# A change to a kernel

A Trainium2 kernel in Tile. Each change is traced through the code before it is run; then its result is given, and at the end why.

## The inputs

From the reference program:

~~~python
D_MODEL = 1024
BATCH = 1
SEQ = 256
DEPTH = 1
CHUNK = 64
M_HEADS = 4
M_HEAD_DIM = D_MODEL // M_HEADS
M_WIDTH = M_HEADS * M_HEAD_DIM
CONV_K = 4
SGU_BLOCK = 128
SGU_GROUPS = 4
SGU_WIDTH = D_MODEL
SGU_GROUP_DIM = SGU_WIDTH // SGU_GROUPS
D_FF = 2816
PROJ_SIZES = (M_WIDTH, M_WIDTH, M_WIDTH, M_WIDTH, M_HEADS, M_HEADS, 2 * SGU_WIDTH, D_MODEL, D_MODEL)
N_PROJ = 4 * M_WIDTH + 2 * M_HEADS + 2 * SGU_WIDTH + 2 * D_MODEL
RMS_EPS = 1e-6
LN_EPS = 1e-5
DEPTH_2 = 2
N_EVEN = (DEPTH_2 + 1) // 2
N_ODD = DEPTH_2 // 2
N_SUB = 3
FFN_RES = 0.5
D_FF_2 = ((8 * D_MODEL // 3 + 127) // 128) * 128
POOL_WINDOWS = (2, 4, 8, 16)
POOL_GROUPS = len(POOL_WINDOWS)
POOL_DIM = D_MODEL // 2
POOL_GROUP_DIM = POOL_DIM // POOL_GROUPS
D_SSM = D_MODEL
SSD_HEADDIM = 64
SSD_HEADS = D_SSM // SSD_HEADDIM
SSD_GROUPS = 2
D_STATE = 128
CONV_DIM = D_SSM + 2 * SSD_GROUPS * D_STATE
SSD_CHUNK = 128
IN_AB = POOL_DIM + D_SSM + CONV_DIM + SSD_HEADS
OUT_AB = POOL_DIM + D_SSM
def setup_inputs(seed=0):
    out = dict(first_inputs(seed))
    for name, value in second_inputs(seed + 1).items():
        if name != "x":
            out[name + "_2"] = value
    return out
def setup_inputs(seed=0):
    import zlib
    import numpy as np
    out = dict(_drawn_inputs(seed))
    spreads = {}
    factors = {'mlstm_conv_b': 8.0,
     'mlstm_b_igate': 8.0,
     'mlstm_head_norm_g': 4.352,
     'sgu_norm_g': 4.095,
     'sgu_norm_b': 8.0,
     'ffn2_norm_g': 3.075,
     'pool_scale_2': 7.122,
     'ssd_conv_b_2': 8.0,
     'ssd_d_2': 8.0,
     'ssd_norm_g_2': 4.354,
     'mla_q_norm_g_2': 8.0,
     'mla_kv_norm_g_2': 8.0}
    for name, (base, spread) in spreads.items():
        noise = np.random.default_rng([zlib.crc32(name.encode()), seed]).standard_normal(out[name].shape)
        drawn = base * np.exp(spread * noise) if base else spread * noise
        out[name] = __import__('jax').numpy.asarray(drawn.astype(out[name].dtype))
    for name, factor in factors.items():
        out[name] = (out[name] * factor).astype(out[name].dtype)
    return out
~~~

## The kernel

This version passes the check below. Parts that the changes do not touch are left out, as marked.

~~~python
from contextlib import ExitStack
import numpy as np
import concourse.bass as bass
import concourse.tile as tile
from concourse import mybir
F32 = mybir.dt.float32
F32R = mybir.dt.float32r
AF = mybir.ActivationFunctionType
ALU = mybir.AluOpType
PSUM = bass.MemoryType.PSUM
P = 128
D = 1024
# ... lines 13 to 28 stand in the diff
    def rows(c):
        return [("rows", wout, idx, k) for k in (2 * c, 2 * c + 1)]
    plan = []
    for c in range(NCH):
        plan += cols(c)
        if 0 < c < NCH - 2:
            plan += rows(c - 1)
    return plan + rows(NCH - 3) + rows(NCH - 2) + rows(NCH - 1)
# ... lines 37 to 41 left out
def _mix_plan():
# ... lines 43 to 53 left out
    return plan + [("rows", "w_mix_out", (0,), k) for k in range(8)]
def _ssd_plan():
    w = "ab_w_in_2"
    plan = _chunk(w, (0,), [(0, 512)])
    for c, tiles in enumerate(((8, 9, 10, 11, 0, 1, 2, 3), (4, 5, 6, 7))):
# ... lines 59 to 61 left out
    return plan + [("rows", "ab_w_out_2", (0,), k) for k in range(12)]
def _mla_plan():
# ... lines 64 to 74 left out
    return plan + [("rows", "mla_w_o_2", (0,), k) for k in range(8)]
STAGES = [
    ("ffn1", _ffn_plan("ffn1_w_in", "ffn1_w_out", (0,))),
# ... lines 78 to 88 left out
def _size(u):
    return D if u[0] == "rows" else u[5] * sum(b - a for a, b in u[3])
def _block(u, arrays):
    w = arrays[u[1]][u[2]]
    if u[0] == "rows":
        return w[u[3] * P:(u[3] + 1) * P]
    k, nk = u[4], u[5]
    rows = w[k * P:(k + nk) * P]
    cols = np.concatenate([rows[:, a:b] for a, b in u[3]], axis=1)
    return cols.reshape(nk, P, -1).transpose(1, 0, 2).reshape(P, -1)
# ... lines 99 to 101 left out
def pack_weights(units, arrays):
    total = sum(_size(u) for u in units) * P
    out = np.empty(total, np.float32)
    off = 0
    for grp in groups(len(units)):
        pair = [units[i] for i in grp]
        n = sum(_size(u) for u in pair)
        view = out[off:off + P * n].reshape(P, n)
# ... lines 110 to 115 left out
def pack_mod(a):
    return np.ascontiguousarray(
        a.reshape(2, D, 9, 8, P).transpose(0, 2, 3, 4, 1)).reshape(144, P, D)
def _pk(v):
    return np.ascontiguousarray(v.reshape(-1, P).T)
def _rep(v):
    return np.ascontiguousarray(np.broadcast_to(v.reshape(1, -1), (P, v.size)))
def _skinny(w):
    return np.ascontiguousarray(w.reshape(8, P, -1).transpose(1, 0, 2)).reshape(P, -1)
VEC = [
    ("g_ffn1", lambda a: _pk(a["ffn1_norm_g"]), 8),
# ... lines 127 to 130 left out
    ("mconv_w", lambda a: np.ascontiguousarray(
        a["mlstm_conv_w"][0].reshape(4, 16, P).transpose(2, 1, 0)).reshape(P, 64), 64),
    ("mconv_b", lambda a: _pk(a["mlstm_conv_b"]), 16),
    ("b_if", lambda a: np.concatenate([_rep(a["mlstm_b_igate"][0]), _rep(a["mlstm_b_fgate"][0])], axis=1), 8),
    ("b_s", lambda a: np.ascontiguousarray(a["sgu_b_s"][0].T), 4),
    ("w_if", lambda a: _skinny(a["w_mix_in"][0][:, MIX_IF:MIX_IF + 8]), 64),
    ("sconv_w", lambda a: np.ascontiguousarray(
        a["ssd_conv_w_2"][0].reshape(4, 12, P).transpose(2, 1, 0)).reshape(P, 48), 48),
# ... lines 139 to 148 left out
VOFF = {}
_o = 0
for _n, _f, _w in VEC:
    VOFF[_n] = (_o, _w)
    _o += _w
NVEC = _o
def pack_vec(a):
    return np.concatenate([f(a) for _, f, _ in VEC], axis=1)
def pack_rows(a):
    return np.stack([a["mlstm_head_norm_g"][0], a["sgu_norm_g"][0], a["sgu_norm_b"][0], a["final_norm_g"],
                     a["final_norm_g_2"], a["c_2"][0]])
def constants():
    ident = np.eye(P, dtype=np.float32)
    tri = np.triu(np.ones((P, P), np.float32))
    neg = np.triu(np.full((P, P), NEG, np.float32), 1)
    inv = (ROPE_THETA ** (-np.arange(0, 32, 2, dtype=np.float64) / 32)).astype(np.float32)
    band = np.zeros((P, 4, 3, P), np.float32)
    s = np.arange(S)[:, None]
    t = np.arange(S)[None, :]
    for g, win in enumerate((2, 4, 8, 16)):
        full = np.where((s <= t) & (s > t - win), 1.0 / np.minimum(t + 1.0, win), 0.0) - (s == t)
# ... lines 170 to 172 left out
    return ident, np.concatenate([tri, neg, _rep(inv)], axis=1), band.reshape(P, -1)
class Builder:
    RAW_BUFS = 3
    MAIN = 6
    LAG = 1
    LAGS = (2, 4, 5, 6)
    SLOTS = ((1, 1, 1, 2, 2),)
    AHEAD = 2
    NB = (7, 0, 6)
    PEND = 2
# ... lines 183 to 188 stand in the diff
    FFN_AT = (3, 2)
    SSD_HELD = 5
    SSD_FAST = 4
    SSD_GRANT = 2
    SSD_AT = {"d3": 4, "dec": 7, "pool": 4, "pool2": 6, "exp": (10, 11), "cb": 6, "mmul": (12, 14), "y1": (12, 19),
              "y2": (15, 20), "y3a": (13, 19), "y3b": (17, 21), "zpost": (18, 23), "ytr": (21, 26), "silu": 1, "xt": 3}
    def __init__(self, ctx, tc, aps, stages):
        self.tc, self.nc, self.ctx, self.aps = tc, tc.nc, ctx, aps
# ... lines 197 to 202 left out
        for gi, grp in enumerate(self.groups):
# ... lines 204 to 209 left out
        self.raws = {}
        self.next_raw = 0
        self.next_split = 0
        self.taken = 0
        self.freed = 0
        self.ready = {}
        self.where = {}
        self.main_free = self.MAIN
# ... lines 218 to 224 left out
        self.clock = 0
# ... lines 226 to 237 left out
        self.pend = None
        self.rstd = [None, None]
    def pool(self, name, bufs, space=None):
# ... lines 241 to 243 left out
    def slot(self, i, shape, dtype, name):
        return self.p_slot.tile(shape, dtype, tag="s%d" % i, name=name)
    def _load_raw(self):
        i = self.next_raw
        o, n = self.offs[i]
        t = self.p_raw.tile([P, 2 * D], F32, tag="raw", name="raw")
        self.nc.sync.dma_start(out=t[:, 0:n], in_=self.aps["wts"][o:o + P * n].rearrange("(p n) -> p n", p=P))
        self.raws[i] = t
        self.next_raw += 1
    def grant(self, slots):
        used = set(self.where.values()) | {w for _, w in self.recycle}
# ... lines 255 to 261 left out
    def _recycle(self, force=False):
        while self.recycle and (force or self.recycle[0][0] <= self.clock):
            w = self.recycle.pop(0)[1]
            if w is None:
                self.main_free += 1
            elif w in self.granted:
                self.extra_free.append(w)
    def _split_one(self):
        u = self.next_split
        gi, base, last = self.group_of[u]
        while self.next_raw <= gi:
            self._load_raw()
        n = _size(self.units[u])
        src = self.raws[gi][:, base:base + n]
        if self.main_free:
            self.main_free -= 1
            self.where[u] = None
            t = self.p_split.tile([P, 2, DP], F32R, tag="sp", name="sp")
        else:
            w = self.extra_free.pop(0)
            self.where[u] = w
            t = self.slot(w, [P, 2, DP], F32R, "sx") if w < 8 else None
        if t is None:
            hi, lo = (self.p_gate.tile([P, D], F32R, tag="gate", name="sg") for _ in range(2))
        else:
            a, b = SHIFT if self.units[u][0] == "cols" and self.units[u][5] == 8 else (0, 0)
            hi, lo = t[:, 0, a:a + D], t[:, 1, b:b + D]
        self.nc.scalar.activation(out=hi[:, 0:n], in_=src, func=AF.Copy)
        self.nc.vector.tensor_tensor(out=lo[:, 0:n], in0=src, in1=hi[:, 0:n], op=ALU.subtract)
        self.ready[u] = (hi, lo)
        self.next_split += 1
        if last:
            del self.raws[gi]
            while self.next_raw < len(self.offs) and len(self.raws) < self.RAW_BUFS:
                self._load_raw()
    def pump(self, most=99):
        while most and self.next_split < len(self.units) and (self.main_free or self.extra_free):
            self._split_one()
            most -= 1
    def take(self):
        u = self.taken
        while self.next_split <= u:
            if not (self.main_free or self.extra_free):
                self._recycle(True)
            self._split_one()
        self.taken += 1
        return self.ready.pop(u)
    def free(self):
        self.recycle.append((self.clock + self.LAG, self.where.pop(self.freed)))
        self.freed += 1
        self.tick()
    def tick(self):
        self.clock += 1
        self._recycle()
        if not self.paused:
            self.pump(1 if self.slow and self.next_split - self.taken >= 5 else 2)
# ... lines 318 to 323 left out
    def after(self, n, f):
        self.todo.append((self.clock + n, self.seq, f))
        self.seq += 1
    def run_due(self, force=False):
        while True:
            due = sorted(x for x in self.todo if force or x[0] <= self.clock)
# ... lines 330 to 333 left out
    def _mod_load(self):
        t = self.p_mraw.tile([P, D], F32, tag="mraw", name="mraw")
        self.nc.sync.dma_start(out=t, in_=self.aps["mod"][self.mod_next_raw])
# ... lines 337 to 341 left out
    def mod_one(self):
# ... lines 343 to 351 left out
        src = self.mod_raw.pop(i)
        acc = self.mod_acc
        nc.vector.scalar_tensor_tensor(out=src, in0=src, scalar=1.0, in1=self.c_act, op0=ALU.mult, op1=ALU.mult,
# ... lines 355 to 360 left out
    def mod_finish(self, seg, acc):
# ... lines 362 to 365 left out
        if part % 3 == 2:
# ... lines 367 to 371 left out
            self.after(4, fin)
# ... lines 373 to 377 left out
    def mod_bcast(self, seg, v):
        nc = self.nc
        g = self.p_gate.tile([P, D], F32, tag="gate", name="gate")
        for h in range(2):
            ps = self.tp()
            for j in range(4):
                k = 4 * h + j
                nc.tensor.transpose(ps[:, j * P:(j + 1) * P], v[:, k:k + 1].to_broadcast([P, P]), self.ident)
            nc.scalar.activation(out=g[:, h * 512:(h + 1) * 512], in_=ps, func=AF.Copy,
                                 scale=(1.0 if seg % 9 == 5 else 0.5))
        self.mod_gate[seg] = g
    def mod_need(self, seg):
        while self.mod_piece < (seg + 1) * 8:
# ... lines 391 to 396 stand in the diff
    def mm(self):
        return self.p_ps.tile([P, 512], F32, tag="mm", name="mm")
    def tp(self):
        return self.p_ps.tile([P, 512], F32, tag="tp", name="tp")
    def scr(self, name="scr"):
        return self.p_xn.tile([P, D], F32, tag="xn", name=name)
    def small(self, n, name="sm"):
        return self.p_small.tile([P, n], F32, tag="sm%d" % n, name=name)
    def rsqrt(self, src, n=1):
        out = self.small(n, "rs")
        self.nc.gpsimd.tensor_tensor(out=out, in0=src, in1=self.mhalf[:, 0:n], op=ALU.pow)
        return out
    def row_bc(self, i, out):
        self.nc.sync.dma_start(out=out, in_=self.aps["rows"][i].partition_broadcast(P))
    def row_gate(self, i):
        t = self.p_gate.tile([P, D], F32, tag="gate", name="row")
        self.row_bc(i, t)
        return t
    def mm3(self, out, ah, al, bh, bl, first, last):
        nc = self.nc
        nc.tensor.matmul(out, ah, bh, start=first, stop=False)
        nc.tensor.matmul(out, ah, bl, start=False, stop=False)
        nc.tensor.matmul(out, al, bh, start=False, stop=last)
    def setup(self):
        nc = self.nc
        self.p_const = self.pool("const", 1)
        self.p_misc = self.pool("misc", 1)
        self.p_raw = self.pool("rawp", self.RAW_BUFS)
        self.p_split = self.pool("split", self.MAIN)
        self.p_slot = self.pool("slot", 1)
        self.p_xT = self.pool("xT", 1)
        self.p_x = self.pool("x", 1)
        self.p_xn = self.pool("xn", 2)
        self.p_mraw = self.pool("mrawp", 3)
        self.p_gate = self.pool("gate", 3)
        self.p_vec = self.pool("mvec", 8)
# ... lines 433 to 464 stand in the diff
        nc = self.nc
        ss = self.small(2, "ss")
        for h in range(2):
            sl = slice(h * 512, (h + 1) * 512)
            nc.scalar.activation(out=junk[:, sl], in_=src[:, sl], func=AF.Square, scale=1.0 / 32.0,
                                 accum_out=ss[:, h:h + 1])
        ms = self.small(1, "ms")
        nc.vector.scalar_tensor_tensor(out=ms, in0=ss[:, 0:1], scalar=RMS_EPS, in1=ss[:, 1:2], op0=ALU.add,
                                       op1=ALU.add)
        return ms, ss
    def scaled(self, out, src, r):
        for h in range(2):
            sl = slice(h * 512, (h + 1) * 512)
            self.nc.vector.tensor_scalar(out=out[:, sl], in0=src[:, sl], scalar1=r, scalar2=None, op0=ALU.mult)
    def norm_a(self, t, nx, halves=(0, 1)):
        nc = self.nc
        x, fg = self.x[t], nx["end"]
        if nx["fold"]:
            return x
        if 0 in halves:
            self.stat = self.scr("xn"), self.small(2, "ss"), self.small(2, "sg")
        xn, ss, sg = self.stat
        for h in halves:
            sl = slice(h * 512, (h + 1) * 512)
            nc.scalar.activation(out=xn[:, sl], in_=x[:, sl], func=AF.Square, scale=1.0 / 32.0,
                                 accum_out=ss[:, h:h + 1])
            if fg is not None:
                nc.vector.tensor_tensor(out=x[:, sl], in0=x[:, sl], in1=fg[:, sl], op=ALU.mult)
                nc.scalar.activation(out=xn[:, sl], in_=x[:, sl], func=AF.Square, scale=1.0 / 32.0,
                                     accum_out=sg[:, h:h + 1])
        if 1 not in halves:
            return None
        ms = self.small(1, "ms")
        nc.vector.scalar_tensor_tensor(out=ms, in0=ss[:, 0:1], scalar=RMS_EPS, in1=ss[:, 1:2], op0=ALU.add,
                                       op1=ALU.add)
        if fg is None:
            self.scaled(xn, x, self.rsqrt(ms))
            return xn
        m2 = self.small(1, "m2")
        nc.vector.tensor_tensor(out=m2, in0=sg[:, 0:1], in1=sg[:, 1:2], op=ALU.add)
        nc.vector.scalar_tensor_tensor(out=m2, in0=ms, scalar=RMS_EPS, in1=m2, op0=ALU.mult, op1=ALU.add)
        r2 = self.rsqrt(m2)
        r = self.rsqrt(ms)
# ... lines 508 to 514 stand in the diff
        banks = []
        for b in range(2):
            ps = self.tp().rearrange("p (k t) -> p k t", k=4)
            for j in range(4):
                k = 4 * b + j
                nc.tensor.transpose(ps[:, j, :], src[:, k * P:(k + 1) * P], self.ident)
# ... lines 521 to 531 stand in the diff
                                            op=ALU.mult)
                nc.scalar.activation(out=vb[1][:, j], in_=banks[1][:, j], func=AF.Copy, scale=g[:, 4 + j:5 + j])
            else:
                nc.vector.tensor_scalar(out=vb[0][:, j], in0=banks[0][:, j], scalar1=g[:, j:j + 1],
                                        scalar2=sh[:, j:j + 1], op0=ALU.mult, op1=ALU.add)
                nc.scalar.activation(out=vb[1][:, j], in_=banks[1][:, j], func=AF.Identity, scale=g[:, 4 + j:5 + j],
                                     bias=sh[:, 4 + j:5 + j])
        for b in range(2):
# ... lines 540 to 547 stand in the diff
            nc.gpsimd.tensor_tensor(out=r, in0=ms, in1=self.mhalf[:, 0:1], op=ALU.pow)
            self.rstd[t] = r
    def new_xT(self):
        self.xh = self.p_xT.tile([P, 8, S], F32R, tag="xh", name="xh")
        self.xl = self.p_xT.tile([P, 8, S], F32R, tag="xl", name="xl")
    def residual(self, t, accs, gate, halves=(0, 1)):
        nc = self.nc
        x = self.x[t]
        for h in halves:
            sl = slice(h * 512, (h + 1) * 512)
            if isinstance(gate, float):
                nc.vector.scalar_tensor_tensor(out=x[:, sl], in0=accs[h], scalar=gate, in1=x[:, sl], op0=ALU.mult,
                                               op1=ALU.add)
            else:
                nc.vector.tensor_tensor(out=accs[h], in0=accs[h], in1=gate[:, sl], op=ALU.mult)
                nc.vector.tensor_tensor(out=x[:, sl], in0=accs[h], in1=x[:, sl], op=ALU.add)
    def mod_start(self):
        self.row_bc(5, self.c_act)
        for i in range(3):
# ... lines 567 to 581 stand in the diff
            hi, lo = units[i]
            ah, al = lhs(k, t)
            for h in range(2):
                sl = slice(h * 512, (h + 1) * 512)
                nc.tensor.matmul(accs[t][h], ah, hi[:, sl], start=(k == 0), stop=False)
                nc.tensor.matmul(accs[t][h], ah, lo[:, sl], start=False, stop=False)
                if k == last:
                    nc.tensor.matmul(accs[t][h], al, hi[:, sl], start=False, stop=True)
            if k != last:
                for h in range(2):
                    sl = slice(h * 512, (h + 1) * 512)
                    nc.tensor.matmul(accs[t][h], al, hi[:, sl], start=False, stop=False)
            if release:
                self.free()
            if hooks and i in hooks:
                hooks[i]()
    def out_unit(self, lhs, accs, k, last):
        u = self.take()
        self.out_pass([u], lhs, accs, 0, [k], last, False)
        self.out_pass([u], lhs, accs, 1, [k], last, True)
    def finish(self, lhs, accs, ks, last, gate, nxt, hooks=None, units=None):
        gate = gate()
        nx = nxt()
        n = len(ks)
        if units is None:
            units = [self.take() for _ in ks]
            self.out_pass(units, lhs, accs, 0, ks, last, False, hooks)
        if nx is not None:
            self.residual(0, accs[0], gate)
        else:
            self.last_tile(0, [(0, 512, accs[0][0], None), (512, D, accs[0][1], None)], gate)
            rest = self.tp()[:, 0:256]
            def project(a, b, acc, first):
                for u, k in zip(units, ks):
                    ah, al = lhs(k, 1)
                    self.mm3(acc, ah, al, u[0][:, a:b], u[1][:, a:b], first and k == ks[0], k == last)
            self.last_tile(1, [(0, 512, accs[1][0], lambda acc: project(0, 512, acc, False)),
                               (512, D, accs[1][1], lambda acc: project(512, 768, acc[:, 0:256], False)),
                               (768, D, rest, lambda acc: project(768, D, acc, True))], gate)
            return
        s0 = self.norm_a(0, nx)
# ... lines 623 to 630 left out
        hook(self.NB[1] if nx["fold"] else self.NB[2] if nx["end"] is not None else self.NB[0],
             lambda: self.norm_b(0, s0, nx))
        hook(h0, lambda: (self.residual(1, accs[1], gate, (0,)), self.norm_a(1, nx, (0,))))
# ... lines 634 to 637 left out
        s1 = self.norm_a(1, nx, (1,))
        self.pend = lambda: self.norm_b(1, s1, nx)
        self.slow = True
    def out_half_pass(self, units, lhs, acc, t, ks, last, early, hooks):
        order = [(i, h) for i in range(early) for h in range(2)]
        order += [(i, h) for h in range(2) for i in range(early, len(ks))]
        for step, (i, h) in enumerate(order):
            hi, lo = units[i]
            ah, al = lhs(ks[i], t)
            sl = slice(h * 512, (h + 1) * 512)
            self.mm3(acc[h], ah, al, hi[:, sl], lo[:, sl], ks[i] == 0, ks[i] == last)
            if h:
                self.free()
            for f in hooks.get(step, ()):
                f()
    def last_tile(self, t, pieces, gate):
        nc = self.nc
        x, xn = self.x[t], self.scr("xn")
        n = len(pieces)
        ss = self.small(n, "sl")
        for i, (a, b, acc, run) in enumerate(pieces):
            if run is not None:
                run(acc)
            sl = slice(a, b)
            nc.vector.tensor_tensor(out=acc, in0=acc, in1=gate[:, sl], op=ALU.mult)
            nc.vector.tensor_tensor(out=x[:, sl], in0=acc, in1=x[:, sl], op=ALU.add)
            if i < n - 1:
                sl = slice(a, min(b, pieces[i + 1][0]))
            nc.scalar.activation(out=xn[:, sl], in_=x[:, sl], func=AF.Square, scale=1.0 / 32.0,
# ... lines 667 to 669 left out
            if i == n - 1:
                ms = self.small(1, "ms")
                nc.vector.scalar_tensor_tensor(out=ms, in0=ss[:, i - 1:i], scalar=RMS_EPS, in1=ss[:, i:i + 1],
                                               op0=ALU.add, op1=ALU.add)
                r = self.rsqrt(ms)
            nc.vector.tensor_tensor(out=x[:, sl], in0=x[:, sl], in1=self.fg[:, sl], op=ALU.mult)
        m = 640
        out = self.aps["out"][t * P:(t + 1) * P]
        nc.vector.tensor_scalar(out=xn[:, 0:m], in0=x[:, 0:m], scalar1=r, scalar2=None, op0=ALU.mult)
        nc.scalar.activation(out=xn[:, m:D], in_=x[:, m:D], func=AF.Copy, scale=r)
        nc.sync.dma_start(out=out[:, 0:m], in_=xn[:, 0:m])
        nc.scalar.dma_start(out=out[:, m:D], in_=xn[:, m:D])
    def in_chunk(self, outs, nk, n, lhs, first=False, then=None):
        nu = nk // 2
        units = [None] * nu
        def part(o, units, t, i, m):
            hi, lo = units[i]
            for j in range(2):
                k = 2 * i + j
                ah, al = lhs(k, t)
                self.mm3(o[t][:, 0:m], ah, al, hi[:, j * m:(j + 1) * m], lo[:, j * m:(j + 1) * m], k == 0,
                         k == nk - 1)
        if first:
            p, self.pend = self.pend, None
            units = [self.take() for _ in range(nu)]
# ... lines 695 to 701 left out
            if then is not None and self.clock:
                for i in range(max(0, min(self.AHEAD, nu - 1, self.next_split - self.taken))):
                    self.ahead.append(self.take())
                    part(then[0], self.ahead, 0, i, then[1])
            for i in range(nu):
                part(outs, units, 1, i, n)
                self.free()
# ... lines 709 to 712 left out
        for i in range(nu):
            if i >= n_ahead:
                units[i] = self.take()
                part(outs, units, 0, i, n)
            part(outs, units, 1, i, n)
            self.free()
    def x_lhs(self, k, t):
        sl = slice(t * P, (t + 1) * P)
# ... lines 721 to 726 stand in the diff
        accs = [[None, None], [None, None]]
        row = [None]
        def hT(c):
            return hbuf[c % 2][:, (c // 2) % 2]
        def post(c, outs):
            for t in range(2):
                sg = buf[:, t]
                h = buf[:, 2 + 2 * (c % 3) + t]
                if fold:
                    nc.scalar.activation(out=sg, in_=outs[t][:, 0:256], func=AF.Silu, scale=self.rstd[t])
                    nc.vector.scalar_tensor_tensor(out=h, in0=outs[t][:, 256:512], scalar=self.rstd[t], in1=sg,
# ... lines 738 to 741 left out
        def trans(c):
            dst = hT(c)
            for t in range(2):
                h = buf[:, 2 + 2 * (c % 3) + t]
                ps = self.tp()[:, 0:256].rearrange("p (k t) -> p k t", k=2)
                for j in range(2):
                    nc.tensor.transpose(ps[:, j, :], h[:, j * P:(j + 1) * P], self.ident)
                hi, lo = (dst[:, i, :, t * P:(t + 1) * P] for i in range(2))
                nc.scalar.activation(out=hi, in_=ps, func=AF.Copy)
                nc.vector.tensor_tensor(out=lo, in0=ps, in1=hi, op=ALU.subtract)
        def scale_row():
            row[0] = self.p_misc.tile([P, S], F32, tag="skw", name="rrow")
            ps = self.tp()
            for t in range(2):
                nc.tensor.transpose(ps[:, t * P:(t + 1) * P], self.rstd[t].to_broadcast([P, P]), self.ident)
# ... lines 757 to 770 stand in the diff
            g, u = (o.rearrange("p (m t) -> p m t", m=2) for o in outs)
            if fold:
                r = row[0].unsqueeze(1).to_broadcast([P, 2, S])
                nc.vector.tensor_tensor(out=sg, in0=g, in1=r, op=ALU.mult)
                nc.scalar.activation(out=sg, in_=sg, func=AF.Silu)
                nc.vector.tensor_tensor(out=h, in0=u, in1=r, op=ALU.mult)
                nc.vector.tensor_tensor(out=h, in0=h, in1=sg, op=ALU.mult)
            else:
                nc.scalar.activation(out=sg, in_=g, func=AF.Silu)
                nc.vector.tensor_tensor(out=h, in0=u, in1=sg, op=ALU.mult)
        def chan_split(c):
            h, dst = buf[:, 2 + 2 * (c % 3):4 + 2 * (c % 3)], hT(c)
            nc.scalar.activation(out=dst[:, 0], in_=h, func=AF.Copy)
            nc.vector.tensor_tensor(out=dst[:, 1], in0=h, in1=dst[:, 0], op=ALU.subtract)
        def lhs(k, t):
            d = hT(k // 2)
            sl = slice(t * P, (t + 1) * P)
# ... lines 788 to 806 stand in the diff
            if c == 1:
                units = [self.take(), self.take()]
                self.out_pass(units, lhs, accs, 0, [0, 1], last, False)
                self.out_pass(units, lhs, accs, 1, [0, 1], last, True)
            elif 0 < c < NCH - 2:
# ... lines 812 to 818 stand in the diff
            if c == NCH - 3:
                self.mod_rate = 0.0
        self.revoke()
        self.finish(lhs, accs, list(range(last - 5, last + 1)), last, gate, nxt, {0: lambda: chan_split(NCH - 1)})
    def conv_a(self, ps, tmp, w, b):
        nc = self.nc
        nc.scalar.activation(out=tmp, in_=ps, func=AF.Identity, scale=w[:, 3:4], bias=b)
# ... lines 826 to 828 left out
    def m_tile(self):
        hi, lo = self.take()
        ps = self.mm()[:, 0:S]
        for k in range(8):
            sl = slice(k * P, (k + 1) * P)
            self.mm3(ps, hi[:, sl], lo[:, sl], self.xh[:, k, :], self.xl[:, k, :], k == 0, k == 7)
        return ps
    def skinny(self, name, n):
        nc = self.nc
        w = self.p_misc.tile([P, 2, 128], F32R, tag="skw", name="skw")[:, :, 0:8 * n]
        nc.scalar.activation(out=w[:, 0], in_=self.v(name), func=AF.Copy)
        nc.vector.tensor_tensor(out=w[:, 1], in0=self.v(name), in1=w[:, 0], op=ALU.subtract)
        buf = self.p_misc.tile([16, S], F32, tag="skT", name="skT")[0:n]
        def project():
            ps = self.tp()[0:n, 0:S]
            for k in range(8):
                sl = slice(k * n, (k + 1) * n)
                self.mm3(ps, w[:, 0, sl], w[:, 1, sl], self.xh[:, k], self.xl[:, k], k == 0, k == 7)
            nc.scalar.activation(out=buf, in_=ps, func=AF.Copy)
        def turn():
            ps = self.tp()
# ... lines 850 to 864 left out
    def misc(self, shape, name):
        return self.p_misc.tile(shape, F32, tag=name, name=name)
    def mix(self, gate, nxt, fold):
# ... lines 868 to 870 left out
        qT = self.slot(0, [P, 8, S], F32, "qT")
        kT = self.slot(1, [P, 8, S], F32, "kT")
        vx = self.slot(2, [P, 2112], F32, "vx")[:, 0:2056].rearrange("p (t h d) -> p t h d", t=2, h=4)
        tok = self.misc([P, 16], "tok")
# ... lines 875 to 879 left out
        def g1():
            ps = if_run()
            nc.vector.tensor_tensor(out=ifs, in0=ps.rearrange("p (t c) -> p t c", t=2),
                                    in1=self.v("b_if").unsqueeze(1).to_broadcast([P, 2, 8]), op=ALU.add)
# ... lines 884 to 886 left out
            nc.scalar.activation(out=y, in_=y, func=AF.Exp, scale=-1.0)
            self.log1p(y, w, p)
            nc.vector.scalar_tensor_tensor(out=f, in0=f, scalar=0.0, in1=p, op0=ALU.min, op1=ALU.subtract)
        def g2():
            gw = st["gw"] = self.slot(4, [4, 6, S], F32, "gw")
            ps = self.tp()
# ... lines 893 to 899 left out
            nc.vector.tensor_tensor(out=gw[:, 3], in0=ps[0:4, 0:S], in1=gw[:, 2], op=ALU.subtract)
# ... lines 901 to 903 left out
        def g3():
            gw = st["gw"]
            ps = self.tp()
# ... lines 907 to 909 left out
            nc.vector.tensor_copy(out=tok, in_=ps[:, 0:16])
        def g4(h):
            E = st["E"]
            ps = self.tp()
            nc.tensor.matmul(ps[:, 0:S], self.ident[0:4, h:h + 1].to_broadcast([4, P]), st["gw"][:, 4], start=True,
# ... lines 915 to 985 left out
        for h in range(4):
# ... lines 987 to 995 left out
            if h == 0:
                rows = st["rows"] = self.slot(7, [P, 2, D], F32, "rows")
# ... lines 998 to 1004 left out
        rows = st["rows"]
# ... lines 1006 to 1023 left out
        def s1(t):
# ... lines 1025 to 1098 left out
    def ssd(self, gate, nxt, fold):
# ... lines 1100 to 1202 left out
        outs = [self.mm(), self.mm()]
# ... lines 1204 to 1227 left out
        T = self.SSD_AT
# ... lines 1229 to 1263 left out
        def ytr(g, t):
# ... lines 1265 to 1273 left out
            hi, lo = (yT[g][:, i, :, t * P:(t + 1) * P] for i in range(2))
# ... lines 1275 to 1280 left out
        for g, tiles in enumerate(((8, 9, 10, 11, 0, 1, 2, 3), (4, 5, 6, 7))):
# ... lines 1282 to 1291 left out
        def lhs(k, t):
            src, j = (yp, k) if k < 4 else (yT[(k - 4) // 4], (k - 4) % 4)
            sl = slice(t * P, (t + 1) * P)
            return src[:, 0, j, sl], src[:, 1, j, sl]
        held = self.SSD_HELD
# ... lines 1297 to 1305 left out
    def rope_tables(self, wait=0):
# ... lines 1307 to 1309 left out
        pos_i = self.pos_i
        pos = self.misc([P, 2], "pos")
# ... lines 1312 to 1322 left out
        for _ in range(5):
# ... lines 1324 to 1335 left out
        self.after(wait, last) if wait else last()
# ... lines 1337 to 1348 left out
    def mla(self, gate, nxt, fold):
        nc = self.nc
        scale = 1.0 / float(np.sqrt(96.0))
# ... lines 1352 to 1360 left out
        def q_split(c, t):
# ... lines 1362 to 1368 left out
            hi, lo = (a[:, 3 * c:3 * c + 3, t * P:(t + 1) * P] for a in qkvT)
            nc.scalar.activation(out=hi, in_=v, func=AF.Copy)
            nc.vector.tensor_tensor(out=lo, in0=v, in1=hi, op=ALU.subtract)
        def kv_split():
# ... lines 1373 to 1380 left out
            hi, lo = (a[:, 6:8] for a in qkvT)
            nc.scalar.activation(out=hi, in_=v, func=AF.Copy)
            nc.vector.tensor_tensor(out=lo, in0=v, in1=hi, op=ALU.subtract)
        def q_rstd():
            for t in range(2):
                ms = self.small(1, "ms")
# ... lines 1387 to 1394 left out
        for c in range(3):
# ... lines 1396 to 1413 left out
            for t in range(2):
# ... lines 1415 to 1419 left out
                else:
                    nc.scalar.activation(out=qa[t][:, 768:1024], in_=outs[t][:, 0:256], func=AF.Copy)
                    nc.scalar.activation(out=tmp[:, t, 0:256], in_=outs[t][:, 0:256], func=AF.Square,
                                         scale=1.0 / 16.0, accum_out=ssk[t])
# ... lines 1424 to 1435 left out
        def ukv(which, half):
            outs = [self.mm(), self.mm()]
            self.in_chunk(outs, 2, 512, sub_lhs(kvT))
            for t in range(2):
                dst = kx[t] if which == 0 else vx[:, t]
                nc.scalar.activation(out=dst[:, 8 * half:8 * half + 8, 0:64],
                                     in_=outs[t].rearrange("p (h d) -> p h d", d=64), func=AF.Copy,
                                     scale=rkv[:, t:t + 1])
        def uq_nope(half):
            outs = [self.mm(), self.mm()]
            self.in_chunk(outs, 6, 512, sub_lhs(qaT))
            for t in range(2):
                nc.scalar.activation(out=qx[t][:, 8 * half:8 * half + 8, 0:64],
                                     in_=outs[t].rearrange("p (h d) -> p h d", d=64), func=AF.Copy,
                                     scale=rq[:, t:t + 1])
# ... lines 1451 to 1516 left out
        def slot(i):
            if 0 <= i - lg < 16 and (i - lg) % 2 == 1:
                st_g((i - lg) // 2)
            if 0 <= i - le < 16:
                st_e(i - le)
            if 0 <= i - ld < 16:
                st_d(i - ld)
            if 0 <= i - lb < 16:
                st_b(i - lb)
            if i < 16:
                st_a(i)
        nslot = [0]
        def slots(n):
            for _ in range(n):
                if nslot[0] < total:
                    slot(nslot[0])
                    nslot[0] += 1
        self.mod_rate = self.mod_left / 16.0
        outs = [self.mm(), self.mm()]
# ... lines 1536 to 1542 left out
        work += [self.scr("att"), self.scr("att")]
        oT.append(self.slot(0, [P, 2, 4, S], F32R, "oT0"))
        for i, n in enumerate(self.SLOTS[0]):
            self.after(1 + i, lambda n=n: slots(n))
# ... lines 1547 to 1549 left out
        oT.append(self.slot(1, [P, 2, 4, S], F32R, "oT1"))
        accs = [[self.mm(), self.mm()], [self.mm(), self.mm()]]
        score_ps += accs[1]
        self.mod_rate = 0.0
        def o_lhs(k, t):
            sl = slice(t * P, (t + 1) * P)
# ... lines 1556 to 1558 left out
        for k in range(8):
            slots(max(0, 2 * k + 2 + lg + (1 if k < 7 else 0) - nslot[0]))
            if k == 0:
                self.pump()
                self.revoke()
            units.append(self.take())
            if k == self.MLA_PRE[0]:
                self.grant((3, 4, 5, 6, 7))
                self.pump(self.MLA_PRE[1])
# ... lines 1568 to 1571 left out
def program(tc, aps, stages):
# ... lines 1573 to 1575 left out
    with tc.manual_schedule(), ctx:
        b = Builder(ctx, tc, aps, stages)
# ... lines 1578 to 1580 left out
        def entry(i):
# ... lines 1582 to 1585 left out
            if name not in seg0:
                return {"g": b.v("g_" + name), "sh": None, "end": None, "fold": name != "mix"}
# ... lines 1588 to 1590 left out
            return {"g": b.mod_vec.pop(seg + 1), "sh": b.mod_vec.pop(seg), "end": end, "fold": False}
# ... lines 1592 to 1597 left out
        if aps.get("mod") is not None:
# ... lines 1599 to 1601 left out
            else:
                b.after(b.MOD_START, b.mod_start)
        b.begin(entry(0))
        for i, name in enumerate(names):
            b.mod_left += MOD_PIECES[name] if aps.get("mod") is not None else -1000
            b.mod_rate = 0.0
            run = {"mix": b.mix, "ssd": b.ssd, "mla": b.mla}.get(name, b.ffn)
            if name == "ffnA1":
# ... lines 1610 to 1621 stand in the diff
        "cst": np.concatenate([ident, pack_vec(a), cst], axis=1),
        "sgu": np.ascontiguousarray(a["sgu_w_s"][0].transpose(2, 0, 1)),
        "pool": np.concatenate([band, np.ascontiguousarray(a["pool_w_2"][0].transpose(1, 0, 2)).reshape(P, -1)],
                               axis=1),
        "pos": np.ascontiguousarray(a["positions_2"].reshape(2, P).T),
    }
def kernel(**inputs):
    import concourse.bacc as bacc
    from concourse.bass_utils import run_bass_kernel_spmd
    a = {k: np.asarray(v) for k, v in inputs.items()}
    packed = host_arrays(a, STAGES)
    nc = bacc.Bacc("TRN2", target_bir_lowering=False, num_devices=1, dynamic_dma_scratch_size=2048)
    arrays, aps = {}, {}
    for name in INS:
        arr = packed[name]
        arrays["in_" + name] = arr
        aps[name] = nc.dram_tensor("in_" + name, arr.shape, mybir.dt.from_np(arr.dtype), kind="ExternalInput").ap()
    aps["out"] = nc.dram_tensor("out_0", (S, D), F32, kind="ExternalOutput").ap()
    with tile.TileContext(nc) as tc:
        program(tc, aps, STAGES)
    r = run_bass_kernel_spmd(nc, [arrays], core_ids=[0])
    return r.results[0]["out_0"].reshape(1, S, D)
~~~

## The check

Each version is built for the chip and then run in the instruction-level simulator with its race detector on. The run must end, and the outputs must be finite and agree with the reference within bounds. A version can fail by a data race, a semaphore race, a deadlock, NaN or inf, wrong values, a read of memory that it has not written, or a refusal by the build. The simulator fills memory that was never written with NaN and refuses most reads of bytes that still belong to an earlier tile. Tile gives a tile its slot at its first write; tiles of one tag take their slots in the order in which the code first writes them, while other ready work may be reordered; a deadlock over slots is found when the kernel is built.

## Change 1, to the kernel above

~~~diff
--- before.py
+++ after.py
@@ -13,16 +13,17 @@
 S = 256
 FF = 2816
 NCH = FF // 256
-TOK_CHUNKS = 2
 RMS_EPS = 1e-6
 LN_EPS = 1e-5
 ROPE_THETA = 10000.0
 NEG = -1.0e30
 DP = D + 64
 SHIFT = (16, 48)
+def tok_chunks(win):
+    return 0 if win == "ffn1_w_in" else 2
 def _ffn_plan(win, wout, idx):
     def cols(c):
-        if c >= TOK_CHUNKS:
+        if c >= tok_chunks(win):
             return [u for o in (0, FF) for m in range(2) for u in _mtile(win, idx, o + c * 256 + m * 128)]
         return [("cols", win, idx, [(c * 256, c * 256 + 256), (FF + c * 256, FF + c * 256 + 256)], k, 2)
                 for k in range(0, 8, 2)]
@@ -183,6 +184,7 @@
     PEND_MLA = 3
     MLA_PRE = (6, 1)
     TAIL = 5
+    WARM = (9, 2, 1, 1)
     MOD_START = 8
     MIX_AT = {"g": (2, 4, 7), "g4": 6, "g5": 10, "silu": 2, "hs": (6, 5), "hn": (11, 8), "s1": (1, 2), "s2": (6, 8),
               "merge": (2, 2)}
@@ -391,6 +393,9 @@
             self.mod_left -= 1
             self.mod_one()
         self.mod_flush()
+    def v_of(self, t, name):
+        o, w = VOFF[name]
+        return t[:, P + o:P + o + w]
     def v(self, name, i=0, n=None):
         o, w = VOFF[name]
         return self.vec[:, o + i:o + i + (w if n is None else n)]
@@ -433,32 +438,42 @@
         self.p_small = self.pool("small", 8)
         self.p_ps = self.pool("ps", 4, PSUM)
         self.x = [self.p_x.tile([P, D], F32, tag="x%d" % t, name="x%d" % t) for t in range(2)]
-        for h in range(2):
-            sl = slice(h * 512, (h + 1) * 512)
-            nc.sync.dma_start(out=self.x[0][:, sl], in_=self.aps["x"][0:P, sl])
+        self.xin = self.slot(7, [P, 8, S], F32, "xin")
         cst = self.p_const.tile([P, NVEC + 3 * P + 16], F32, name="cst")
-        lead = P + 32
-        nc.scalar.dma_start(out=cst[:, 0:lead], in_=self.aps["cst"][:, 0:lead])
-        self._load_raw()
+        g = self.v_of(cst, "g_ffn1")
+        nc.scalar.dma_start(out=g, in_=self.v_of(self.aps["cst"], "g_ffn1"))
+        raw = self.p_raw.tile([P, 2 * D], F32, tag="raw", name="raw")
+        self.raws[0] = raw
+        self.next_raw = 1
+        w0 = self.aps["wts"][0:P * D].rearrange("(p n) -> p n", p=P)
+        xT = self.aps["xT"].rearrange("p (k t) -> p k t", k=8)
+        for i in range(4):
+            sl = slice(i * S, (i + 1) * S)
+            nc.sync.dma_start(out=self.xin[:, 2 * i:2 * i + 2], in_=xT[:, 2 * i:2 * i + 2])
+            nc.scalar.dma_start(out=raw[:, sl], in_=w0[:, sl])
         self.ident = cst[:, 0:P]
         self.vec = cst[:, P:P + NVEC]
         self.tri = cst[:, P + NVEC:2 * P + NVEC]
         self.neg = cst[:, 2 * P + NVEC:3 * P + NVEC]
         self.inv = cst[:, 3 * P + NVEC:3 * P + NVEC + 16]
+        self.ones = self.p_const.tile([P, P], F32, name="ones")
+        nc.vector.memset(self.ones, 1.0)
         self.warm = self.p_const.tile([P, 1], F32, name="warm")
         nc.vector.memset(self.warm, 0.0)
         self.preload(AF.Silu)
+        self.warm_ps = self.mm()
+        self.spin(self.WARM[0])
         self._load_raw()
         self._load_raw()
-        nc.sync.dma_start(out=self.x[1], in_=self.aps["x"][P:2 * P, :])
-        nc.sync.dma_start(out=cst[:, lead:], in_=self.aps["cst"][:, lead:])
+        nc.sync.dma_start(out=self.x[0], in_=self.aps["x"][0:P, :])
+        self.cst = cst
         self.pos_i = self.p_const.tile([P, 2], mybir.dt.int32, name="pos_i")
-        nc.sync.dma_start(out=self.pos_i, in_=self.aps["pos"])
-        self.ones = self.p_const.tile([P, P], F32, name="ones")
-        nc.vector.memset(self.ones, 1.0)
         self.mhalf = self.p_const.tile([P, 8], F32, name="mhalf")
         nc.vector.memset(self.mhalf, -0.5)
         self.c_act = self.p_const.tile([P, D], F32, name="c_act")
+    def spin(self, n):
+        for _ in range(n):
+            self.nc.tensor.matmul(self.warm_ps[:, 0:P], self.ones, self.ones, start=True, stop=True)
     def preload(self, func):
         self.nc.scalar.activation(out=self.warm, in_=self.warm, func=func)
     def sumsq(self, t, junk, src):
@@ -508,7 +523,7 @@
         self.scaled(xn, x, r2)
         self.scaled(x, x, r)
         return xn
-    def norm_b(self, t, src, nx, start=False):
+    def norm_b(self, t, src, nx):
         nc = self.nc
         g, sh = nx["g"], nx["sh"]
         tsl = slice(t * P, (t + 1) * P)
@@ -521,11 +536,7 @@
             banks.append(ps)
         vs = self.scr("v") if nx["fold"] else src
         vb = [vs[:, b * 512:(b + 1) * 512].rearrange("p (k t) -> p k t", k=4) for b in range(2)]
-        if start:
-            for b in range(2):
-                nc.vector.tensor_tensor(out=vb[b], in0=banks[b],
-                                        in1=g[:, 4 * b:4 * b + 4].unsqueeze(2).to_broadcast([P, 4, P]), op=ALU.mult)
-        for j in range(0 if start else 4):
+        for j in range(4):
             if sh is None:
                 if j == 0:
                     nc.vector.tensor_tensor(out=vb[0], in0=banks[0], in1=g[:, 0:4].unsqueeze(2).to_broadcast([P, 4, P]),
@@ -540,8 +551,6 @@
             hi, lo = self.xh[:, 4 * b:4 * b + 4, tsl], self.xl[:, 4 * b:4 * b + 4, tsl]
             nc.scalar.activation(out=hi, in_=vb[b], func=AF.Copy)
             nc.vector.tensor_tensor(out=lo, in0=vb[b], in1=hi, op=ALU.subtract)
-            if start:
-                self.pump(1)
         if nx["fold"]:
             ms, _ = self.sumsq(t, self.scr("sq"), self.x[t])
             r = self.p_misc.tile([P, 1], F32, tag="rstd%d" % t, name="rstd")
@@ -567,15 +576,40 @@
             self.after(2 + 2 * i, self._mod_load)
         self.after(3, lambda: self.nc.scalar.activation(out=self.c_act, in_=self.c_act, func=AF.Silu))
     def begin(self, nx):
+        nc = self.nc
+        g = nx["g"]
         self.new_xT()
-        s0 = self.norm_a(0, nx)
-        if nx["fold"]:
-            self.norm_b(0, s0, nx, True)
-        else:
-            self.norm_b(0, s0, nx)
-            self.pump(2)
-        s1 = self.norm_a(1, nx)
-        self.pend = lambda: self.norm_b(1, s1, nx)
+        self.main_free -= 1
+        self.where[0] = None
+        t = self.p_split.tile([P, 2, DP], F32R, tag="sp", name="sp")
+        hi, lo = (t[:, i, o:o + D] for i, o in enumerate(SHIFT))
+        src = self.raws[0]
+        for i in range(4):
+            sl = slice(i * S, (i + 1) * S)
+            for k in (2 * i, 2 * i + 1):
+                nc.scalar.activation(out=self.xh[:, k], in_=self.xin[:, k], func=AF.Copy, scale=g[:, k:k + 1])
+                nc.vector.scalar_tensor_tensor(out=self.xl[:, k], in0=self.xin[:, k], scalar=g[:, k:k + 1],
+                                               in1=self.xh[:, k], op0=ALU.mult, op1=ALU.subtract)
+            nc.scalar.activation(out=hi[:, sl], in_=src[:, sl], func=AF.Copy)
+            nc.vector.tensor_tensor(out=lo[:, sl], in0=src[:, sl], in1=hi[:, sl], op=ALU.subtract)
+        self.ready[0] = (hi, lo)
+        self.next_split = 1
+        del self.raws[0]
+        self._load_raw()
+        nc.sync.dma_start(out=self.x[1], in_=self.aps["x"][P:2 * P, :])
+        o, w = VOFF["g_ffn1"]
+        for sl in (slice(0, P + o), slice(P + o + w, NVEC + 3 * P + 16)):
+            nc.sync.dma_start(out=self.cst[:, sl], in_=self.aps["cst"][:, sl])
+        nc.sync.dma_start(out=self.pos_i, in_=self.aps["pos"])
+        def stat(t):
+            ms, _ = self.sumsq(t, self.scr("sq"), self.x[t])
+            r = self.p_misc.tile([P, 1], F32, tag="rstd%d" % t, name="rstd")
+            nc.gpsimd.tensor_tensor(out=r, in0=ms, in1=self.mhalf[:, 0:1], op=ALU.pow)
+            self.rstd[t] = r
+        self.pump(2)
+        stat(0)
+        self.pump(1)
+        stat(1)
     def out_pass(self, units, lhs, accs, t, ks, last, release, hooks=None):
         nc = self.nc
         for i, k in enumerate(ks):
@@ -721,6 +755,7 @@
         return self.xh[:, k, sl], self.xl[:, k, sl]
     def ffn(self, gate, nxt, fold):
         nc = self.nc
+        tok = 0 if self.clock == 0 else 2
         buf = self.slot(0, [P, 8, 256], F32, "hbuf")
         hbuf = [self.slot(i, [P, 2, 2, 2, S], F32R, "hT%d" % i) for i in (1, 2)]
         self.grant((3, 4, 5, 6, 7))
@@ -757,14 +792,15 @@
             nc.scalar.activation(out=row[0], in_=ps[:, 0:S], func=AF.Copy)
         def chan_chunk(c):
             outs = [self.tp(), self.tp()]
-            for o in outs:
-                for m in range(2):
-                    hi, lo = self.take()
-                    for k in range(8):
-                        sl = slice(k * P, (k + 1) * P)
-                        self.mm3(o[:, m * S:(m + 1) * S], hi[:, sl], lo[:, sl], self.xh[:, k], self.xl[:, k], k == 0,
-                                 k == 7)
-                    self.free()
+            for n in range(4):
+                o = outs[n // 2][:, n % 2 * S:(n % 2 + 1) * S]
+                hi, lo = self.take()
+                for k in range(8):
+                    sl = slice(k * P, (k + 1) * P)
+                    self.mm3(o, hi[:, sl], lo[:, sl], self.xh[:, k], self.xl[:, k], k == 0, k == 7)
+                    if c == n == tok and k in (1, 3, 5):
+                        self.spin(self.WARM[(k + 1) // 2])
+                self.free()
             return outs
         def chan_post(c, outs):
             sg, h = (buf[:, i:i + 2] for i in (0, 2 + 2 * (c % 3)))
@@ -788,19 +824,21 @@
             return d[:, 0, k % 2, sl], d[:, 1, k % 2, sl]
         last = 2 * NCH - 1
         for c in range(NCH):
-            if c == 0:
+            if c == 0 and tok:
                 outs, outs1 = [self.tp(), self.tp()], [self.mm(), self.mm()]
                 self.in_chunk(outs, 8, 512, self.x_lhs, True, (outs1, 512))
-            elif c < TOK_CHUNKS:
+            elif c < tok:
                 outs = outs1
                 self.in_chunk(outs, 8, 512, self.x_lhs)
             else:
                 outs = chan_chunk(c)
-            if c < TOK_CHUNKS:
+            if c == 0 and not tok:
+                self.after(2, lambda outs=outs: (scale_row(), chan_post(0, outs)))
+            elif c < tok:
                 post(c, outs)
             else:
                 chan_post(c, outs)
-            if c == 0 and fold:
+            if c == 0 and fold and tok:
                 self.after(2, scale_row)
             if c == 1:
                 accs = [[self.mm(), self.mm()], [self.mm(), self.mm()]]
@@ -812,7 +850,7 @@
                 for k in (2 * c - 2, 2 * c - 1):
                     self.out_unit(lhs, accs, k, last)
             if c < NCH - 1:
-                self.after(self.FFN_AT[c > 0], lambda c=c: (trans if c < TOK_CHUNKS else chan_split)(c))
+                self.after(self.FFN_AT[c > 0], lambda c=c: (trans if c < tok else chan_split)(c))
             self.slow = c < 1
             if c == (3 if self.clock < 40 else 1):
                 self.mod_rate = self.mod_left / (48.0 - 6.0 * c)
@@ -1610,12 +1648,13 @@
                 b.after(16, lambda: b.rope_tables(3))
             run(lambda i=i: gate(i), lambda i=i: entry(i + 1), name in ("ffn1", "ffn2"))
             b.run_due(True)
-INS = ["x", "wts", "mod", "rows", "cst", "sgu", "pool", "pos"]
+INS = ["x", "xT", "wts", "mod", "rows", "cst", "sgu", "pool", "pos"]
 def host_arrays(a, stages):
     ident, cst, band = constants()
     units = [u for s in stages for u in s[1]]
     return {
         "x": np.ascontiguousarray(a["x"][0]),
+        "xT": np.ascontiguousarray(a["x"][0].T.reshape(8, P, S).transpose(1, 0, 2)).reshape(P, -1),
         "wts": pack_weights(units, a),
         "mod": pack_mod(a["mod_w_2"]),
         "rows": pack_rows(a),
~~~

### Trace

1. The hunks in the diff's order.
 - Plan: `TOK_CHUNKS` becomes `tok_chunks(win)`, 0 for `ffn1_w_in` and 2 otherwise. This reorders ffn1's first weight units.
 - `WARM = (9, 2, 1, 1)` is added, and `v_of` indexes a column range of `cst`.
 - `setup`: `xin` in slot tag `s7`; DMAs for `g_ffn1`, four quarters of `xT` and four of raw 0; `ones` set earlier; `warm_ps = self.mm()`, PSUM tag `mm`; `spin(9)`.
 - `norm_b` loses `start`.
 - `begin` splits x and unit 0 by quarters, loads x[1], the rest of `cst` and `pos`, and computes `rstd`.
 - `ffn`: `tok`; a flattened `chan_chunk` with spins; new branches for `tok == 0`.
 - Host: a new input `xT`.

2. Plan against consumer. Does `tok` agree with the plan in each feed-forward block? `tok = 0 if self.clock == 0 else 2`. `clock` moves only in `tick`, among the printed lines, and `begin` calls `pump`, not `free`, so ffn1 sees 0. Later blocks follow many `free` calls and see 2. The plan gives ffn1 `_mtile` units from c = 0, four per chunk (gate m = 0, 1, then up m = 0, 1). `chan_chunk` takes four, with n = 0, 1 filling `outs[0]` and n = 2, 3 filling `outs[1]`. The two agree.

3. Unit 0 and raw 0. `w0` is `wts[0:P * D]` with row pitch D, and `del self.raws[0]` follows a single unit. This needs the first group to hold one unit of 1024 columns. `_size` gives 8 * 128 = 1024 for an `_mtile` unit. The body of `groups` is left out, so the grouping cannot be settled from the printed lines. The offsets inside the split tile come from `SHIFT`, the same pair that `_split_one` uses for a `cols` unit with 8 blocks, so they match.

4. Are x and the constants written before they are read? `xT` on the host is `x.T.reshape(8, P, S).transpose(1, 0, 2)`, so partition p, block k, token t holds x[t, k*128+p]. That is the layout of `xh[:, k]`. `g` is written under the `cst` tile by its own DMA, and `b.v("g_ffn1")` names the same columns P+o to P+o+8. The remaining `cst` ranges, [0, P+o) and [P+o+w, end), do not overlap it, and `ident` is first used by `scale_row`, which follows in the code. `stat(1)` reads x[1] after its DMA. `mhalf` is set in `setup`. The new `scalar_tensor_tensor` in `begin` has both inputs in SBUF on all 128 partitions, starting in the same quadrant. Tile supplies the waits. No fault here.

5. Raw and slot tags. `setup` loads raws 0, 1, 2 into three buffers. `begin` loads raw 3 only after the last reads of raw 0 in the code, so that slot can be released. `xin` in `s7` is last read in `begin`, before `self.grant((3, 4, 5, 6, 7))` lets a split tile use `s7`. That order closes it.

6. The `tp` tag, 4 slots, in ffn1. Chunk 0's `outs` stay live until `chan_post(0, outs)`, scheduled 2 ticks on. In chunk 1, n = 0 and n = 1 write only `outs[0]`, and the second `free` makes the clock due. `scale_row` then writes one more `tp` tile. Live: 2 (chunk 0) + 1 (chunk 1) + 1 = 4. `chan_post(0)` then releases two before chunk 1's `outs[1]` is written. `FFN_AT[0] = 3` puts `chan_split(0)` one tick after that, before `out_pass` at c = 1 reads its result. The slots suffice.

7. The `mm` tag. `self.p_ps = self.pool("ps", 4, PSUM)` gives 4 slots to `mm` and 4 to `tp`: 8 tiles of 2 KiB, which is all 8 banks the Trainium skill's PSUM page gives per partition. `warm_ps` is an `mm` tile, first written by `spin(9)` in `setup`, so it holds one of the four. When is its last access? The lines are:
 `if c == n == tok and k in (1, 3, 5):`
 `self.spin(self.WARM[(k + 1) // 2])`
 In ffn1, tok = 0: true at c = 0, n = 0, giving 2, 1 and 1 matmuls. If that were all, the tile would be free before c = 1.

8. Does the condition hold elsewhere? The chain means c == n and n == tok. In a later block tok = 2, c = 2 goes to `chan_chunk(2)` because `c < tok` is false, and n runs 0 to 3. At n = 2 it reads 2 == 2 == 2, which is true. So `spin` runs again for k = 1, 3, 5 in every later feed-forward block. Such blocks exist: `run` falls back to `b.ffn`, and the call names `("ffn1", "ffn2")` and tests `"ffnA1"`. Nothing printed reassigns `warm_ps`; it is the one tile made in `setup`.

9. What does this do to the slot? A tile's release depends on all its accessors, so `warm_ps` cannot be released until the last spin of the last feed-forward block. In ffn1 at c == 1, `accs = [[self.mm(), self.mm()], [self.mm(), self.mm()]]` asks for four `mm` tiles. `out_pass(..., 0, [0, 1], ...)` writes accs[0][0] and accs[0][1], then the pass for t = 1 writes accs[1][0] and accs[1][1]. That is the first use of `mm` after `warm_ps`, since ffn1's chunks take `tp`. Slots: warm_ps 1, then three accumulators fill 2, 3, 4. accs[1][1] finds none.

10. Can one of the three free up first? All accumulators stay open until `finish`, where k reaches `last` = 21 and `residual` reads them. That comes after the t = 1 matmuls of c = 1 in the code, so none is released. The fourth waits for `warm_ps`, whose last access is a TensorE matmul in a later block that needs ffn1's result and stands behind the waiting matmul on the same engine. The cycle closes on itself.

11. Would the spins be harmless to data otherwise? `warm_ps` is never read in the printed lines, and `spin` uses `start=True` on its own bank, while the Trainium skill's PSUM page confines such a clear to the bank it writes. So no wrong value comes from it; the harm is the held slot alone. The other `mm` users in `mix`, `ssd` and `mla` come later and are not reached.

12. Weighing. The retained `mm` slot is certain on every schedule, because four accumulators and a live `warm_ps` need five slots of a tag that has four. The unseen grouping of raw 0 is only an open point. The intended single warm-up window reappears through `c == n == tok` at 2. The forecast is a slot deadlock found when the kernel is built, at ffn1's c = 1.

Verdict before the run: it deadlocks (chance of passing: 6 in 100).

### Result

The version deadlocked.

~~~text
DeadlockException: Deadlock detected!
Tile mm_468 (needed by I-483, InstMatmult from kernel.py::620) is waiting for a slot of tag 'mm' (without tag= or offset=, a tile's tag is its name) of pool 'ps' (bufs=4); all of that tag's slots are held by mm_115, mm_465, mm_466, mm_467.
Tile sp_487 (needed by I-488, InstActivation from kernel.py::291) is waiting for a slot of tag 'sp' (without tag= or offset=, a tile's tag is its name) of pool 'split' (bufs=6); all of that tag's slots are held by sp_295, sp_327, sp_361, sp_388, sp_426, sp_455.
Tile raw_499 (needed by I-500, InstDMACopy from kernel.py::252) is waiting for a slot of tag 'raw' (without tag= or offset=, a tile's tag is its name) of pool 'rawp' (bufs=3); all of that tag's slots are held by raw_333, raw_391, raw_458.
If the tiles on a line above must be live at the same time, raise bufs= for their tag or give some of them another tag.
  line 1679, in kernel: with tile.TileContext(nc) as tc:
~~~

## Trying a fix

Steps 7 to 10 found it: mm_468 is the fourth accumulator; mm_465 to mm_467 and mm_115, the warm-up tile, hold tag mm's four slots. The spin condition in `chan_chunk` must be confined to the block with `tok` 0, which keeps the intended warm-up.

~~~diff
--- before.py
+++ after.py
@@ -799,5 +799,5 @@
                     sl = slice(k * P, (k + 1) * P)
                     self.mm3(o, hi[:, sl], lo[:, sl], self.xh[:, k], self.xl[:, k], k == 0, k == 7)
-                    if c == n == tok and k in (1, 3, 5):
+                    if c == n == tok == 0 and k in (1, 3, 5):
                         self.spin(self.WARM[(k + 1) // 2])
                 self.free()
~~~

The last spin now falls in chunk 0 of ffn1, so the warm-up tile can be released before the four accumulators are first written at c == 1, and four slots suffice. No new tile or access is added. What remains open is what the deadlock hid: the grouping of raw 0, left out of the print. A pass is likely. Chance of passing: 88 in 100.

The patched version passed the check.

The pass confirms that the later spins held the slot, and it settles what the forecast left open, raw 0's grouping, so far as the check reaches; the patched version was not run on a chip. The patch cures the fault: the stray matmuls are gone, no order is added, and ffn1's warm-up spins all stay. It gives up nothing that the change set out to do. The print shows no second place to mend.

## Why change 1 failed

Tile's release of a tile depends on all its accessors; that rule, from Tile's slot handling, decides the case, and a write that nobody reads counts as well. Before the change no warm-up tile existed: the `mm` tiles of `outs1` were read by `post` before the accumulators were first written, so the tag's four slots were free for them.

On a chip. The build stops while the instructions are being ordered, so no program exists and nothing reaches a chip.

The trace in hindsight. The trace's forecast of a deadlock was right. Step 8 decided it, by evaluating the chained comparison at tok = 2; steps 9 and 10 count the slots. One reason in step 10 is false: the later spin does not need ffn1's result, since `spin` reads only `self.ones`; what holds it back is its place behind the waiting matmul on the same engine, which step 10 also names. For the same reason, step 12's "certain on every schedule" holds only while that order is kept. Step 3 left raw 0's grouping open on a left-out body; the patched version keeps those lines and passes, which settles it for this check. Step 6's count of four `tp` tiles is borne out too, since the patched version leaves `scale_row` on `tp` and builds.

To carry over. When a change adds a long-lived tile to a tag whose slots later tiles need, evaluate the condition on each of its accesses, read or write, for every value its variables take in later calls, and count that tile among the live ones until the last access.
